# A change to a kernel

A Trainium2 kernel in raw Bass. Each change is traced through the code before it is run; then its result is given, and at the end why.

## The inputs

From the reference program:

~~~python
D_MODEL = 1024
BATCH = 1
SEQ = 128
DEPTH = 1
DEC_BATCH = 1
DEC_SEQ = 128
PAST_LEN = 128
GRID_W = 64
D_S5 = 768
S5_H = 16
N_S5_GROUPS = D_S5 // S5_H
S5_STATE = 64
D_FNET = D_MODEL - D_S5
N_FNET_GROUPS = 4
FNET_GW = D_FNET // N_FNET_GROUPS
N_EXPERTS = 32
TOP_K = 4
D_FF = D_MODEL
SWIGLU_LIMIT = 7.0
SWIGLU_ALPHA = 1.702
RMS_EPS = 1e-6
DT_MIN = 1e-3
DT_MAX = 1e-1
POS_TEMP = 10000.0
kernel_name = 'hymba_s5_fnet_moe_diffusion_step'
_drawn_inputs = setup_inputs
def setup_inputs(seed: int = 0) -> dict:
    key = jax.random.key(seed)
    ks = jax.random.split(key, 32)
    f32 = jnp.float32
    def nrm(k, shape, scale):
        return scale * jax.random.normal(k, shape, f32)
    G, P, H, E, D = N_S5_GROUPS, S5_STATE, S5_H, N_EXPERTS, D_MODEL
    lam_im = jnp.broadcast_to(jnp.pi * jnp.arange(P, dtype=f32), (DEPTH, 2, G, P)) + nrm(ks[7], (DEPTH, 2, G, P), 0.01)
    return {
        'x_prompt': nrm(ks[0], (BATCH, SEQ, D), 1.0),
        'x_sample': nrm(ks[1], (DEC_BATCH, DEC_SEQ, D), 1.0),
        'c': nrm(ks[2], (DEC_BATCH, D), 1.0),
        'state_s5_re': nrm(ks[3], (DEC_BATCH, DEPTH, 2, G, P), 0.3),
        'state_s5_im': nrm(ks[4], (DEC_BATCH, DEPTH, 2, G, P), 0.3),
        'c_ctx': nrm(ks[5], (D,), 1.0),
        'w_ada': nrm(ks[6], (DEPTH, D, 6 * D), D ** -0.5),
        'b_ada': nrm(ks[8], (DEPTH, 6 * D), 0.01),
        'norm1_g': 1.0 + nrm(ks[9], (DEPTH, D), 0.02),
        'w_in': nrm(ks[10], (DEPTH, D, D), D ** -0.5),
        's5_lam_re': -0.5 + nrm(ks[11], (DEPTH, 2, G, P), 0.01),
        's5_lam_im': lam_im,
        's5_log_dt': jax.random.uniform(ks[12], (DEPTH, 2, G), f32, math.log(DT_MIN), math.log(DT_MAX)),
        's5_b_re': nrm(ks[13], (DEPTH, 2, G, P, H), (2 * H) ** -0.5),
        's5_b_im': nrm(ks[14], (DEPTH, 2, G, P, H), (2 * H) ** -0.5),
        's5_c_re': nrm(ks[15], (DEPTH, 2, G, H, P), (2 * P) ** -0.5),
        's5_c_im': nrm(ks[16], (DEPTH, 2, G, H, P), (2 * P) ** -0.5),
        's5_d': nrm(ks[17], (DEPTH, D_S5), 1.0),
        's5_w_glu': nrm(ks[18], (DEPTH, D_S5, D_S5), D_S5 ** -0.5),
        'w_fnet': nrm(ks[19], (DEPTH, N_FNET_GROUPS, FNET_GW, FNET_GW), FNET_GW ** -0.5),
        'w_out': nrm(ks[20], (DEPTH, D, D), D ** -0.5),
        'norm2_g': 1.0 + nrm(ks[21], (DEPTH, D), 0.02),
        'w_router': nrm(ks[22], (DEPTH, D, E), D ** -0.5),
        'b_router': nrm(ks[23], (DEPTH, E), 0.01),
        'w_gate': nrm(ks[24], (DEPTH, E, D, D_FF), D ** -0.5),
        'b_gate': nrm(ks[25], (DEPTH, E, D_FF), 0.01),
        'w_up': nrm(ks[26], (DEPTH, E, D, D_FF), D ** -0.5),
        'b_up': nrm(ks[27], (DEPTH, E, D_FF), 0.01),
        'w_down': nrm(ks[28], (DEPTH, E, D_FF, D), D_FF ** -0.5),
        'b_down': nrm(ks[29], (DEPTH, E, D), 0.01),
        'norm_f_g': 1.0 + nrm(ks[30], (D,), 0.02),
    }
def setup_inputs(seed=0):
    import zlib
    import numpy as np
    out = dict(_drawn_inputs(seed))
    spreads = {}
    factors = {'s5_lam_re': 3.835,
     'b_router': 3.139,
     'b_gate': 8.0,
     'b_up': 8.0,
     'b_down': 8.0,
     'norm_f_g': 2.764}
    for name, (base, spread) in spreads.items():
        noise = np.random.default_rng([zlib.crc32(name.encode()), seed]).standard_normal(out[name].shape)
        drawn = base * np.exp(spread * noise) if base else spread * noise
        out[name] = __import__('jax').numpy.asarray(drawn.astype(out[name].dtype))
    for name, factor in factors.items():
        out[name] = (out[name] * factor).astype(out[name].dtype)
    return out
~~~

## The kernel

This version passes the check below. Parts that the changes do not touch are left out, as marked.

~~~python
import math
from contextlib import ExitStack
import numpy as np
import concourse.bass as bass
from concourse import mybir
F32 = mybir.dt.float32
BF16 = mybir.dt.bfloat16
I32 = mybir.dt.int32
ALU = mybir.AluOpType
ACT = mybir.ActivationFunctionType
AX = mybir.AxisListType
P = 128
D = 1024
# ... lines 14 to 22 left out
NCT = DS5 // P
TC = 2 * NC
NE = 32
SL_ = 32
NR = NE + 4 * 2 * L // SL_
NRT = NR + 1
HALF = 512
QU = D // 4
MODW = 256
EPS = 1e-6
# ... lines 33 to 37 left out
NSLOT = 12
# ... lines 39 to 45 left out
CW = _w
# ... lines 47 to 60 left out
    tt = CH * (r % NC) + r // NC
# ... lines 62 to 92 left out
def laid_out(x):
# ... lines 94 to 107 left out
    w_ada = x['w_ada'][0].reshape(2, 4, P, 6, D).transpose(3, 0, 2, 1, 4).reshape(6, 2, P, 4 * D)
    w_glu = channel_rows(channel_rows(x['s5_w_glu'][0]).T).T
    w_out = np.concatenate([channel_rows(x['w_out'][0][:DS5]), x['w_out'][0][DS5:]])
    biases = np.concatenate([x['b_gate'][0], x['b_up'][0], x['b_down'][0]], axis=1)
    down = x['w_down'].reshape(1, NE, 4, P, 2, D).transpose(0, 1, 3, 2, 4, 5).reshape(1, NE, D, D)
    return [("constants", constant_tile(x['w_fnet'])), ("positions", position_table()),
            ("tokens", token_rows(x['x_prompt'][0], x['x_sample'][0])), ("params", params), ("b", bt), ("c", ct),
            ("rows", rows), ("skip", skip.reshape(2, HS, NP * HS)), ("w_ada", w_ada), ("w_in5", by_partition(x['w_in'][0][:, :DS5], KD)),
            ("w_inf", by_partition(x['w_in'][0][:, DS5:], KD)),
# ... lines 117 to 123 stand in the diff
    with ctx:
        BASE = 128 + SCRATCH
        SLOT = 4 * D * 4
        RING = BASE
        A_OFF = RING + 3 * SLOT
# ... lines 129 to 133 left out
        X_OFF = RING + 11 * SLOT
        HT_OFF = X_OFF + 8192
        F_OFF = RING + NSLOT * SLOT
        def at(name, off, shape, dt=F32):
            n = int(np.prod(shape[1:])) * (2 if dt == BF16 else 4)
            assert off + n <= 229344, name
            return nc.alloc_sbuf_tensor_at(name, shape, dt, offset=off)
        ring = [at(f"ring{i}", RING + i * SLOT, [P, 4, D]) for i in range(NSLOT)]
        HOME = (((9, 10), (5, 6), (3, 4)), ((7, 8), (1, 2), (11, 0)))
# ... lines 143 to 156 left out
        zT = at("zT", A_OFF, [P, NCT, 256])
# ... lines 158 to 169 left out
        x_tok = at("x_tok", X_OFF, [P, 2, D])
# ... lines 171 to 184 left out
        CO = F_OFF + 8192 + 6144
        cst = at("cst", CO, [P, CW])
        CB = CO + _C["triu"][0] * 4
        otmp = at("otmp", CO + _C["ccbd"][0] * 4, [P, HALF])
        selT = at("selT", CB, [P, 2 * P])
# ... lines 190 to 194 left out
        MD = CO + CW * 4
        mod = at("mod", MD, [P, 6 * MODW])
# ... lines 197 to 201 left out
        ys = at("ys", MD + 4096, [P, QU])
# ... lines 203 to 207 left out
        GA = MD + 6 * MODW * 4
# ... lines 209 to 216 left out
        rank = at("rank", GA + 1344, [P, 2, NE])
        comb = at("comb", GA + 1600, [P, 2, NE])
        r1c = at("r1c", GA + 1856, [P, 8])
        cnt = at("cnt", GA + 1888, [NE, 8])
        cmp = at("cmp", GA + 1920, [NE, 68])
        tbl = at("tbl", GA + 2208, [1, 168], I32)
        brt_f = at("brt_f", GA + 3008, [1, 68])
        full_rounds = at("full_rounds", GA + 3296, [NE, 8])
        rsm = at("rsm", GA + 3328, [P, 2, 2])
# ... lines 226 to 243 stand in the diff
                S[name] = ctx.enter_context(nc.semaphore(name))
            return S[name]
        N_T = 10
# ... lines 247 to 253 stand in the diff
            first[n_] = len(bank_of)
            for i_ in range(k_ if isinstance(k_, int) else len(k_)):
                b_ = len(bank_of) % NB if isinstance(k_, int) else k_[i_]
                bank_of.append(b_)
                turn_of.append(uses[b_])
                uses[b_] += 1
        bank_full = sem("bank_full")
        bank_drained = [sem(f"bank_drained{b}") for b in range(8)]
        def bank(stage, i=0):
            return ps[:, bank_of[first[stage] + i], :]
        def claim(pe, stage, i=0):
            n = first[stage] + i
            if turn_of[n]:
                pe.wait_ge(bank_drained[bank_of[n]], turn_of[n])
            return bank(stage, i)
        def filled(eng, stage, i=0):
            eng.wait_ge(bank_full, first[stage] + i + 1)
            return bank(stage, i)
        def drained(ins, stage, i=0):
            ins.then_inc(bank_drained[bank_of[first[stage] + i]], 1)
# ... lines 274 to 280 stand in the diff
        EARLY = (((1, 0), 0), ((1, 1), 1), ((0, 0), 2), ((0, 1), SPARE), ((2, 0), 2), ((2, 1), 0), ((3, 0), 2), ((3, 1), 0),
                 ((4, 0), 2), ((4, 1), 1), ((5, 0), 0), ((5, 1), 2))
        early_home, early_turn, seen = {}, {}, [0] * 4
# ... lines 284 to 294 left out
        def mod_bank(j):
            b, col = ((5, 0), (7, 0), (6, 0), (6, 1), (7, 0), (5, 0))[j]
            return ps[:, b, col * MODW:(col + 1) * MODW]
        block = ctx.enter_context(nc.Block())
        def tok_rows(j, s):
            b = (j % 2) * 64 + s * 32
            return slice(b, b + 32), j // 2
        def store_tokens(eng, j):
            for s, t in ((0, y_prompt), (1, y_sample)):
                rows, tau = tok_rows(j, s)
# ... lines 305 to 310 stand in the diff
            a, b = HOME[turn][m]
            return b != a + 1
        def tile_of(turn, m, k):
            a, b = HOME[turn][m]
            return (ring[a] if k < 4 else ring[b])[:, k % 4] if apart(turn, m) else pairs[a][:, k]
# ... lines 316 to 326 left out
        def _(sp):
            def load(dst, src, s):
                sp.dma_start(dst, src).then_inc(sem(s), 16)
            def early(unit):
                h, turn = early_home[unit], early_turn[unit]
                if turn:
                    sp.wait_ge(early_used[h], turn)
# ... lines 334 to 378 left out
            load(braw[:, :, :].rearrange("p n d -> p (n d)"), biases, "braw_in")
            for i in (1, 2):
                sp.wait_ge(early_used[i], seen[i])
            load(wout[:, :, :].rearrange("p k c -> p (k c)"), w_out, "wout_in")
            def prefetch(e, m):
                load_matrix(W3[m][0, e], e, m)
            def load_matrix(w, turn, m):
                a, b = HOME[turn][m]
                sp.dma_start(pairs[a][:, :, :].rearrange("p k c -> p (k c)"), whole(w)).then_inc(unit_in[turn][m], 16)
# ... lines 388 to 398 stand in the diff
                load(rb[32 * b:32 * b + 32, :, :].rearrange("p n d -> p (n d)"),
                     mods_dram[b % 2:b % 2 + 1, 0:3, :].rearrange("s j d -> s (j d)").broadcast_to([32, 3 * D]), "rb_in")
            sp.wait_ge(bank_full, first["y"] + 3)
            prefetch(0, 0)
            sp.wait_ge(sem("bias_ready"), 1)
            sp.wait_ge(bank_full, first["zT"] + 3)
            prefetch(0, 1)
# ... lines 406 to 418 stand in the diff
            load_half(w_down[0, 1], 1, 1)
# ... lines 420 to 426 stand in the diff
                    for m in range(2):
                        sp.wait_ge(unit_used[m], done)
                        load_matrix(W3[m][0, bass.ds(e, 1)].rearrange("e f c -> (e f) c"), turn, m)
                    down = w_down[0, bass.ds(e, 1)].rearrange("e f c -> (e f) c")
                    if turn == 0:
                        sp.wait_ge(unit_used[3], done)
                        load_matrix(down, turn, 2)
                    else:
# ... lines 435 to 446 stand in the diff
            sp.wait_ge(sem("y_out"), 16 * 8)
        def loc_out(copy, b, i, d):
            kb, r, g2 = i // 4, i // 2 % 2, i % 2
            at0, rows = g2 * G + 16 * kb, slice(64 * d, 64 * d + 64)
            chunks = b[rows].rearrange("p (c x) -> p c x", x=16)
            return copy(SL[rows, 1:NC + 1, r, at0:at0 + 16], chunks[:, ::-1, :] if d else chunks)
        def uc_out(copy, b, tau, n, jj):
            return copy(uc[:, 24 * n:24 * n + 24, 2 * tau + jj, :],
# ... lines 455 to 458 left out
        def one_stream(a, s):
            return a.rearrange("p (a s c) -> p a s c", s=2, c=NC)[:, :, s, :]
# ... lines 461 to 466 left out
        def _(pool):
            pool.memset(mod[:, :], 0.0).then_inc(sem("cleared"), 1)
# ... lines 469 to 483 left out
            pool.wait_ge(sem("mod_sums"), 3)
# ... lines 485 to 487 left out
            for s in range(2):
                pool.tensor_tensor(wrs[:, :, s, :], wrt[:, :, :], modT2[:, 1, :, s].unsqueeze(2).broadcast_to([P, KD, NE]),
                                   ALU.mult).then_inc(sem("wrs_ready"), 1)
            pool.wait_ge(sem("rb_in"), 16 * 4)
            for tau in range(2):
                pool.wait_ge(sem("x2_ready"), 2 * tau + 2)
                if tau:
                    pool.wait_ge(sem("h2_ready"), 2)
                pool.tensor_tensor(h_mid[:, :], x_tok[:, tau, :], rb[:, 2, :], ALU.mult).then_inc(sem("hg_ready"), 1)
# ... lines 497 to 504 left out
        def _(pe):
            ident = C("ident")
# ... lines 507 to 509 left out
            def full(ins):
                ins.then_inc(bank_full, 1)
            def mod_half(j, b_):
                out = mod_bank(j)
                w = early_wait(pe, (j, b_))
                for k in range(4):
                    kk = 4 * b_ + k
                    for q in range(4):
                        ins = pe.matmul(out[32 * q:32 * q + 32, :], cs[:, 2 * kk:2 * kk + 32],
                                        w[:, k, q * MODW:(q + 1) * MODW], start=(kk == 0), stop=(kk == 7 and j < 2),
                                        skip_group_check=True)
                ins.then_inc(early_used[early_home[j, b_]], 1)
                if b_ == 0:
                    return
                if j < 2:
                    pe.wait_ge(early_used[early_home[j, b_]], early_turn[j, b_] + 1)
# ... lines 526 to 594 left out
            pe.wait_ge(bank_drained[6], 1)
# ... lines 596 to 679 left out
            pe.wait_ge(sem("mod_sums"), 3)
            pe.wait_ge(sem("gs2_ready"), 1)
            turn_rows(ps[:, 7, 0:256], 3)
            turn_rows(ps[:, 7, 256:512], 4).then_inc(sem("mT_full"), 1)
# ... lines 684 to 693 left out
            pe.matmul(ps[0:2, 6, 0:NE], C("ones", slice(0, 1))[:, 0:2], brt[:, :], start=False, stop=True,
                      skip_group_check=True).then_inc(sem("lgr_full"), 1)
            pe.wait_ge(sem("wglu_in"), 16)
            pe.wait_ge(sem("zT_ready"), 3)
            for i in range(3):
                b = claim(pe, "glu", i)
                for t in range(2):
                    ct = 2 * i + t
                    for k in range(NCT):
                        ins = pe.matmul(b[:, t * 256:(t + 1) * 256], wglu[:, k, ct * P:(ct + 1) * P], zT[:, k, :],
                                        start=(k == 0), stop=(k == NCT - 1))
                full(ins)
                if i == 1:
# ... lines 707 to 712 stand in the diff
                for k in ks:
                    ins = pe.matmul(b, ycT[:, k, tau * P:(tau + 1) * P], wout[:, k, dh * HALF:(dh + 1) * HALF],
                                    start=(k == first_k), stop=(k == last_k), skip_group_check=True)
                return ins
            def turn_x2(b, tau, i):
                for n in range(4):
                    kt = 4 * i + n
                    ins = tr(b[:, n * P:(n + 1) * P], x_tok[:, tau, kt * P:(kt + 1) * P])
                full(ins)
# ... lines 722 to 734 left out
            pe.wait_ge(sem("mod_sums"), 4)
            pe.wait_ge(sem("lgc_ready"), 1)
            pe.wait_ge(sem("x2_ready"), 2)
# ... lines 738 to 741 left out
            pe.wait_ge(sem("wrs_ready"), 2)
# ... lines 743 to 745 left out
            full(logits(b, 0, 1))
            project_out(o3, 1, 1, range(2, 6), None, None)
            pe.wait_ge(sem("x2_ready"), 3)
            turn_x2(claim(pe, "xT1"), 1, 0)
            full(project_out(o3, 1, 1, range(6, 8), None, KD - 1))
            pe.wait_ge(sem("xT_ready"), 3)
            b = claim(pe, "lg1")
            logits(b, 1, 0)
            pe.wait_ge(sem("x2_ready"), 4)
# ... lines 755 to 760 stand in the diff
                    for dq in range(4):
                        ins = pe.matmul(pX[32 * dq:32 * dq + 32, :], sel[:, tau, :],
                                        h2[:, tau, dq * QU:(dq + 1) * QU], start=(tau == 0), stop=(tau == 1),
                                        skip_group_check=True)
# ... lines 765 to 784 left out
            b = claim(pe, "tb")
            pe.matmul(b[0:1, 0:NRT], C("ones", slice(0, NE))[:, 0:1], cmp[:, 0:NRT], start=True, stop=True)
            pe.matmul(b[0:1, NRT:2 * NRT], cnt[:, 1:2], cmp[:, 0:NRT], start=True, stop=True)
            pe.matmul(b[0:1, 2 * NRT + NE:2 * NRT + NE + 1], cnt[:, 1:2], C("ones", slice(0, NE))[:, 0:1], start=True, stop=True)
            full(pe.matmul(b[0:1, 2 * NRT:2 * NRT + NE], cnt[:, 1:2], C("triu", slice(0, NE))[:, 0:NE],
                           start=True, stop=True))
            turn_x(0)
            pe.wait_ge(sem("tables"), 1)
# ... lines 793 to 811 stand in the diff
                    for k in range(KD):
                        if k == 0:
                            pe.wait_ge(unit_in[turn][m], 16 * pair + 16)
                        for fq in range(4):
                            ins = pe.matmul(out[32 * fq:32 * fq + 32, :], XT[:, k % 2, (k // 2) * 32:(k // 2) * 32 + 32],
                                            tile_of(turn, m, k)[:, fq * QU:(fq + 1) * QU], start=False,
                                            stop=(k == KD - 1), skip_group_check=True)
                    ins.then_inc(unit_used[m], 1)
                    if m == 0:
                        gather(R + 1)
                scatter(R - 1)
                for dq in range(4):
                    ins = pe.matmul(pY[32 * dq:32 * dq + 32, :], selb[:, :], bias3[:, 2, dq * QU:(dq + 1) * QU],
                                    start=True, stop=False, skip_group_check=True)
                ins.then_inc(sem("selb_free"), 1)
                pe.wait_ge(sem("act_ready"), R + 1)
                for n in range(2):
                    ins = tr(pA[:, n * P:(n + 1) * P], acts[:, n::2])
                ins.then_inc(sem("act_turned"), 1)
                turn_x(R + 1)
                pe.wait_ge(sem("selw_ready"), R + 1)
                for tau in range(2):
                    ins = tr(pS[:, tau * P:(tau + 1) * P], selw[:, tau, :, :].rearrange("p a b -> p (a b)"))
# ... lines 835 to 841 stand in the diff
                                        tile_of(turn, 2, k)[:, dq * QU:(dq + 1) * QU], start=False, stop=(k == KD - 1),
                                        skip_group_check=True)
                    if k % 4 == 3:
                        ins.then_inc(unit_used[2 + k // 4], 1)
# ... lines 846 to 859 stand in the diff
            def copy_signal(dst, src, stage, i, s):
                drained(act.copy(dst, src), stage, i)
                emptied(act, stage, i)
# ... lines 863 to 871 left out
            act.copy(P4[0:64, :, :, :], Ap[0:64, :, 3::-1, :]).then_inc(sem("P4_ready"), 1)
            act.copy(P4[64:128, :, :, :], Ap[64:128, :, 0:4, :]).then_inc(sem("P4_ready"), 1)
            copy_signal(cst[:, _C["ccbd"][0]:_C["ccbd"][0] + 512], filled(act, "m12"), "m12", 0, "m12_ready")
            act.copy(Aj[0:64, :, :, :], Ap[0:64, :, 1:5, :]).then_inc(sem("tables_laid"), 1)
            act.copy(Aj[64:128, :, :, :], Ap[64:128, :, 4:0:-1, :]).then_inc(sem("tables_laid"), 1)
# ... lines 877 to 880 left out
            act.copy(a4(0, 0), per_stream(Ap[:, 0, 4, :])).then_inc(sem("tables_laid"), 1)
            act.copy(a4(0, 1), per_stream(Ap[:, 0, 4, :])).then_inc(sem("tables_laid"), 1)
            act.copy(a4(1, 0), per_stream(Ap[:, 1, 4, :])).then_inc(sem("tables_laid"), 1)
            act.mul(a4(1, 1), per_stream(Ap[:, 1, 4, :]), -1.0).then_inc(sem("tables_laid"), 1)
            act.wait_ge(sem("pos_added"), 1)
            for tau in range(2):
                act.activation(h_tok[:, tau, :], x_tok[:, tau, :], ACT.Square, scale=D ** -0.5, accum_out=ss[:, tau:tau + 1])\
                    .then_inc(sem("ss_ready"), 1)
            act.wait_ge(sem("ss_ready"), 2)
            act.activation(ss[:, 4:6], ss[:, 0:2], ACT.Sqrt, bias=EPS).then_inc(sem("rms_ready"), 1)
            act.wait_ge(sem("rs_ready"), 1)
            for tau in range(2):
                act.mul(h_tok[:, tau, :], x_tok[:, tau, :], ss[:, 6 + tau:7 + tau]).then_inc(sem("h_ready"), 1)
            def gt_out(r, stage, i, at):
                b = filled(act, stage, i)
                drained(act.copy(GT[:, r, 4 * at:4 * at + 4, :], b.rearrange("p (k x) -> p k x", x=P)), stage, i)
# ... lines 897 to 902 left out
            for k in (0, 1, 4, 5):
                b = filled(act, "hT", k // 2)[:, (k % 2) * 256:(k % 2 + 1) * 256]
                for s in range(2):
                    act.activation(one_stream(hT[:, k, :], s), one_stream(b, s), ACT.Identity, scale=modT1[:, 0, k, s:s + 1],
                                   bias=modT1[:, 1, k, s:s + 1]).then_inc(sem("hT_act"), 1)
                if k % 2 == 1:
                    act.wait_ge(sem("hT_act"), 4 * (k // 4 + 1))
                    act.sem_inc(bank_drained[bank_of[first["hT"] + k // 2]], 1)
            def uc_halves(n):
                for tau in range(2):
                    b = filled(act, f"u{n}", tau)
                    uc_out(act.copy, b, tau, n, 0).then_inc(sem("uc_ready"), 1)
                    drained(uc_out(act.copy, b, tau, n, 1), f"u{n}", tau)
# ... lines 916 to 925 left out
            act.copy(bb[fwd, :, :, 0, :], gm[fwd, :, :, 3, :]).then_inc(sem("bb_laid"), 1)
            act.copy(bb[bwd, :, :, 1, :], gm[bwd, :, :, 0, :]).then_inc(sem("bb_laid"), 1)
            act.copy(bb[fwd, 0, :, 2, :], gm[fwd, 0, :, 3, :]).then_inc(sem("bb_laid"), 1)
            act.copy(bb[bwd, 0, :, 2, :], gm[bwd, 0, :, 0, :]).then_inc(sem("bb_laid"), 1)
            act.mul(bb[fwd, 1, :, 2, :], gm[fwd, 1, :, 3, :], -1.0).then_inc(sem("bb_laid"), 1)
            act.mul(bb[bwd, 1, :, 2, :], gm[bwd, 1, :, 0, :], -1.0).then_inc(sem("bb_laid"), 1)
# ... lines 932 to 937 left out
            for i in range(12):
                loc_out(act.copy, filled(act, "loc", i), i, 0).then_inc(sem("loc_ready_act"), 1)
            def mod_sum(j):
                act.wait_ge(sem("mod_filled"), max(j, 3) + 1)
                act.activation(mod[:, j * MODW:(j + 1) * MODW], mod_bank(j), ACT.Identity, bias=1.0 if j == 4 else 0.0)\
                    .then_inc(sem("mod_sums"), 1)
# ... lines 944 to 948 left out
            drained(ins, "uf")
            emptied(act, "uf")
            act.sem_inc(sem("ufT_ready"), 1)
            def lay_states(t, halves=(0, 1)):
                act.wait_ge(sem("state"), t + 3)
                for d in halves:
                    state_rows(act.copy, t, d).then_inc(sem("states_laid"), 1)
# ... lines 956 to 976 left out
            for kb in range(3):
                b = filled(act, "y", kb)
                drained(act.activation(Zg[:, kb, :, :].rearrange("p j (k h) -> p k j h", h=HS),
# ... lines 980 to 991 left out
            for kb in range(3):
                b = filled(act, "zT", kb)
                drained(zt_out(act.copy, b, kb), "zT", kb)
                emptied(act, "zT", kb)
                act.sem_inc(sem("zT_ready"), 1)
            act.copy(lgr[:, NE:NE + 2], C("eye", slice(0, 2))[:, 0:2]).then_inc(sem("lgr_ready"), 1)
            act.wait_ge(sem("lgr_full"), 1)
            act.copy(lgr[:, 0:NE], ps[0:2, 6, 0:NE]).then_inc(sem("lgr_ready"), 1)
            for i in range(3):
                if i == 2:
                    act.wait_ge(sem("lgc_full"), 1)
                    act.copy(lgc[:, :], ps[:, 6, 256:256 + NE + 2]).then_inc(sem("lgc_ready"), 1)
                b = filled(act, "glu", i)
                drained(act.activation(ycT[:, 2 * i:2 * i + 2, :], b.rearrange("p (t x) -> p t x", x=256), ACT.Sigmoid),
# ... lines 1006 to 1011 stand in the diff
                for g2 in range(2):
                    act.dma_start(t.rearrange("a b d (k g) p -> (a b g) k d p", g=2)[g2],
                                  fso[NP * g2:NP * g2 + NP, r, :].rearrange("k (d p) -> k d p", d=2))\
                        .then_inc(sem("state_out"), 16)
            def norm2(tau):
                act.wait_ge(sem("x2_ready"), 2 * tau + 2)
                act.activation(h2[:, tau, :], x_tok[:, tau, :], ACT.Square, scale=D ** -0.5, accum_out=ss[:, tau:tau + 1])\
                    .then_inc(sem("ss_ready"), 1)
                act.wait_ge(sem("ss_ready"), 3 + tau)
                act.activation(ss[:, 4 + tau:5 + tau], ss[:, tau:tau + 1], ACT.Sqrt, bias=EPS).then_inc(sem("rms_ready"), 1)
            def scale_row(tau):
                act.wait_ge(sem("hg_ready"), tau + 1)
                act.wait_ge(sem("rs_ready"), tau + 2)
                act.mul(h_mid[:, :], h_mid[:, :], ss[:, 6 + tau:7 + tau]).then_inc(sem("hr_ready"), 1)
            norm2(0)
            scale_row(0)
            for tau, i, stage, n in ((0, 0, "xT0", 0), (0, 1, "xT0", 1), (1, 0, "xT1", 0)):
                b = filled(act, stage, n)
                copy_signal(hT[:, 4 * i:4 * i + 4, tau * P:(tau + 1) * P], b.rearrange("p (k x) -> p k x", x=P),
                            stage, n, "xT_ready")
            norm2(1)
# ... lines 1033 to 1042 stand in the diff
            empty_x(0)
            act.wait_ge(sem("tables"), 1)
            total = act.value_load(tbl[0:1, 2 * NRT + NE:2 * NRT + NE + 1], min_val=NE, max_val=NR)
            with act.Fori(0, total) as R:
                act.wait_ge(sem("gcl_ready"), R + 1)
# ... lines 1048 to 1064 stand in the diff
            act.wait_ge(sem("state_out"), 64)
        @block.vector
        def _(dve):
            n_ = [0]
            def link(ins):
                n_[0] += 1
                ins.then_inc(sem("dve_chain"), 1)
                dve.wait_ge(sem("dve_chain"), n_[0])
            def tt(o, a, b_, op):
                link(dve.tensor_tensor(o, a, b_, op))
# ... lines 1075 to 1146 left out
            dve.wait_ge(sem("rms_ready"), 1)
            link(dve.reciprocal(ss[:, 6:8], ss[:, 4:6]))
            dve.sem_inc(sem("rs_ready"), 1)
# ... lines 1150 to 1159 left out
            dve.sem_inc(bank_drained[bank_of[first["m1T"]]], 1)
            for k in (2, 3, 6, 7):
                b = filled(dve, "hT", k // 2)[:, (k % 2) * 256:(k % 2 + 1) * 256]
                for s in range(2):
                    dve.tensor_scalar(one_stream(hT[:, k, :], s), one_stream(b, s), modT1[:, 0, k, s:s + 1],
                                      modT1[:, 1, k, s:s + 1], ALU.mult, ALU.add).then_inc(sem("hT_dve"), 1)
                if k % 2 == 1:
                    dve.wait_ge(sem("hT_dve"), 4 * (k // 4 + 1))
                    dve.sem_inc(bank_drained[bank_of[first["hT"] + k // 2]], 1)
# ... lines 1169 to 1193 left out
            for i in range(12):
                link(loc_out(dve.tensor_copy, filled(dve, "loc", i), i, 1))
                dve.wait_ge(sem("loc_ready_act"), i + 1)
                dve.sem_inc(bank_drained[bank_of[first["loc"] + i]], 1)
            def both(step):
                return SL[:, step, :, :]
            for step in range(NC):
# ... lines 1201 to 1203 left out
                dve.tensor_tensor(both(step + 1), both(step + 1), scan_p[:, :, :], ALU.add).then_inc(sem("state"), 1)
# ... lines 1205 to 1221 left out
            def residual(tau, dh, stage, i=0):
# ... lines 1223 to 1225 left out
                dve.sem_inc(bank_drained[bank_of[first[stage] + i]], 1)
                tt(x_tok[:, tau, h], x_tok[:, tau, h], otmp[:, :], ALU.add)
                dve.sem_inc(sem("x2_ready"), 1)
            def scales(tau):
                dve.wait_ge(sem("rms_ready"), 2 + tau)
                link(dve.reciprocal(ss[:, 6 + tau:7 + tau], ss[:, 4 + tau:5 + tau]))
                dve.sem_inc(sem("rs_ready"), 1)
                tt(rsm[:, tau, :], lgc[:, NE:NE + 2], ss[:, 6 + tau:7 + tau].broadcast_to([P, 2]), ALU.mult)
            def logits(tau):
# ... lines 1235 to 1239 left out
                dve.sem_inc(bank_drained[bank_of[first[f"lg{tau}"]]], 1)
# ... lines 1241 to 1250 left out
            dve.sem_inc(bank_drained[bank_of[first["xT2"]]], 1)
# ... lines 1252 to 1276 left out
            dve.sem_inc(bank_drained[bank_of[first["rk"]]], 1)
# ... lines 1278 to 1284 left out
            dve.sem_inc(bank_drained[bank_of[first["cu"]]], 1)
            link(dve.tensor_scalar(cmp[:, 0:NRT], C("iota", slice(0, NE))[:, 0:NRT], cnt[:, 4:5], None, ALU.is_ge))
            dve.sem_inc(sem("cmp_ready"), 1)
            def bias_row(e):
                dve.tensor_copy(selb[:, :], cst[0:96, bass.ds(e + _C["eye"][0], 1)].broadcast_to([96, SL_]))\
                    .then_inc(sem("selb_ready"), 1)
            bias_row(0)
            dve.memset(ys[:, :], 0.0).then_inc(sem("ys_ready"), 1)
            b = filled(dve, "tb")
            link(dve.tensor_scalar(tbl[:, 0:NRT], b[0:1, 0:NRT], float(NE - 1), None, ALU.min))
            tt(brt_f[:, 0:NRT], C("iota", slice(0, 1))[:, 0:NRT], b[0:1, NRT:2 * NRT], ALU.subtract)
            link(dve.tensor_scalar(tbl[:, NRT:2 * NRT], brt_f[:, 0:NRT], float(SL_), None, ALU.mult))
# ... lines 1297 to 1303 stand in the diff
            lo = _C["iota"][0]
            def expert_of(r):
                e = dve.value_load(tbl[0:1, bass.ds(r, 1)], min_val=0, max_val=NE - 1)
# ... lines 1307 to 1314 left out
            def select_weighted(r):
                e, slots = expert_of(r)
                for tau in range(2):
                    ins = dve.tensor_scalar(selw[:, tau, :, :], slots.unsqueeze(1).broadcast_to([P, 4, SL_]),
# ... lines 1319 to 1324 stand in the diff
                select_weighted(R)
                dve.wait_ge(unit_used[0], R + 1)
                dve.tensor_scalar(gcl[:, :], pG, 7.0, None, ALU.min).then_inc(sem("gcl_ready"), 1)
                dve.wait_ge(unit_used[1], R + 1)
                dve.tensor_scalar(upc[:, :], pU, 7.0, -7.0, ALU.min, ALU.max).then_inc(sem("upc_ready"), 1)
                dve.wait_ge(sem("upc_ready"), R + 1)
                dve.wait_ge(sem("gcl_ready"), R + 1)
                dve.scalar_tensor_tensor(out=upc[:, :], in0=upc[:, :], scalar=1.0, in1=gcl[:, :], op0=ALU.add,
                                         op1=ALU.mult).then_inc(sem("glin_ready"), 1)
                dve.wait_ge(sem("glin_ready"), R + 1)
                dve.wait_ge(sem("sgm_ready"), R + 1)
                dve.tensor_tensor(acts[:, :], upc[:, :], sgm[:, :], ALU.mult).then_inc(sem("act_ready"), 1)
                dve.wait_ge(sem("selb_free"), R + 1)
                bias_row(e1)
                dve.wait_ge(sem("act_turned"), R + 1)
# ... lines 1340 to 1361 stand in the diff
    from concourse.bass_utils import run_bass_kernel_spmd
    nc = bacc.Bacc("TRN2", target_bir_lowering=False, num_devices=1, dynamic_dma_scratch_size=SCRATCH)
    arrays, args = {}, []
    for name, a in laid_out({k: np.asarray(v) for k, v in inputs.items()}):
        a = np.ascontiguousarray(a)
        arrays[f"in_{name}"] = a
        args.append(nc.dram_tensor(f"in_{name}", a.shape, mybir.dt.from_np(a.dtype), kind="ExternalInput").ap())
# ... lines 1369 to 1373 left out
~~~

## The check

Each version is built for the chip and then run in the instruction-level simulator with its race detector on. The run must end, and the outputs must be finite and agree with the reference within bounds. A version can fail by a data race, a semaphore race, a deadlock, NaN or inf, wrong values, a read of memory that it has not written, or a refusal by the build. The simulator fills memory that was never written with NaN and refuses most reads of bytes that still belong to an earlier tile. The race detector takes semaphore waits and drains, with what follows from them, as order. Queue order serves between TensorE's matmuls and transposes, except in the row-tile case below; on another engine it does not order a compute instruction's write after an earlier compute instruction's read, whatever the distance. It also counts as data races, when nothing orders them, two engines on one PSUM bank and 32-partition quadrant, reads included; two matmuls from different row tiles of one tiling mode into one bank and quadrant; and two Pool instructions in which different Q7 cores both read or both write the same 16 partitions, the cores being counted from each operand's start partition. A wait on an engine's compute instruction covers its earlier compute instructions. Most reads of SBUF or PSUM bytes last written under another tensor's name are refused, padding included.

## Change 1, to the kernel above

~~~diff
--- before.py
+++ after.py
@@ -117,7 +117,7 @@
             ("w_glu", by_partition(w_glu, NCT)), ("w_out", by_partition(w_out, KD)),
             ("biases", np.tile(biases, (3, 1))), ("w_router", by_partition(x['w_router'][0], KD)),
             ("b_router", x['b_router']), ("w_gate", x['w_gate']), ("w_up", x['w_up']), ("w_down", down),
-            ("norm_f_g", x['norm_f_g'])]
+            ("norm_f_g", np.tile(x['norm_f_g'], (P, 1)))]
 def build(nc, cst_d, pos_d, x_d, params_d, b_d, c_d, rows_d, skip_d, w_ada, w_in5, w_inf, w_glu, w_out, biases, w_router,
           b_router, w_gate, w_up, w_down, norm_f_g, y_prompt, y_sample, new_re, new_im):
     ctx = ExitStack()
@@ -226,18 +226,18 @@
         cs = at("cs", GA + 3584, [P, 46])
         ss = at("ss", GA + 3584 + 192, [P, 8])
         wrt = at("wrt", GA + 3584 + 224, [P, KD, NE])
-        END = RING + HOME[0][0][0] * SLOT
-        x_end = at("x_end", END, [P, 2, D])
-        g2s = at("g2s", END + 8192, [P, D])
-        gfs = at("gfs", END + 12288, [P, D])
+        gate2 = (at("gate2_ctx", MD + 5 * 1024, [P, QU]), at("gate2_lat", GA + 3584 + 224, [P, QU]))
+        g2x = at("g2x", GA, [P, QU])
+        slot_w = at("slot_w", GA + 1024, [P, 2])
+        slot_s = at("slot_s", GA + 1056, [P, 2])
+        gfs = at("gfs", RING + HOME[0][0][0] * SLOT, [P, D])
         yo = at("yo", RING + SLOT, [P, 2, D])
         sq_end = at("sq_end", RING + SLOT + 8192, [P, D])
         def C(name, rows=slice(None)):
             a, b = _C[name]
             return cst[rows, a:b]
         ps = ctx.enter_context(nc.psum_tensor("ps", [P, 8, HALF], F32))
-        x_dram = nc.dram_tensor("x_between", [P, 2 * D], F32, kind="Internal").ap()
-        mods_dram = nc.dram_tensor("mod_rows_kept", [2, 4, D], F32, kind="Internal").ap()
+        mods_dram = nc.dram_tensor("mod_rows_kept", [2, 3, D], F32, kind="Internal").ap()
         S = {}
         def sem(name):
             if name not in S:
@@ -247,7 +247,7 @@
         NB = 5
         STAGES = (("m12", 1), ("hT", 4), ("gt0", (6, 0)), ("m1T", (7,)), ("u0", (0, 1)), ("gt0b", (2, 3, 4, 5)), ("gt1", 6),
                   ("u1", 2), ("U", 3), ("loc", 12), ("uf", 1), ("Z", 2), ("K", 4), ("yf", 1), ("y", 3), ("fin", 1),
-                  ("zT", 3), ("glu", (2, 3, 4)), ("o", (0, 1, 2)), ("xT0", (5, 6)), ("lg0", (4,)), ("xT1", (5,)),
+                  ("zT", 3), ("glu", (2, 3, 4)), ("g2", (7,)), ("o", (0, 1, 2)), ("xT0", (5, 6)), ("lg0", (4,)), ("xT1", (5,)),
                   ("o3", (3,)), ("xT2", (6,)), ("lg1", (7,)), ("rk", (5,)), ("cu", (7,)), ("tb", (4,)))
         first, bank_of, turn_of, uses = {}, [], [], [0] * 8
         for n_, k_ in STAGES:
@@ -274,7 +274,9 @@
         def emptied(eng, stage, i=0):
             n = first[stage] + i
             eng.wait_ge(bank_drained[bank_of[n]], turn_of[n] + 1)
-        OUT = [[ps[:, dq, tau * QU:(tau + 1) * QU] for dq in range(4)] for tau in range(2)]
+        OUT = [[ps[:, 2 * tau + dq // 2, dq % 2 * QU:(dq % 2 + 1) * QU] for dq in range(4)] for tau in range(2)]
+        def out_tokens(tau):
+            return ps[:, 2 * tau:2 * tau + 2, :].rearrange("p b x -> p (b x)")
         pG, pU, pX, pY = (ps[:, b, 0:QU] for b in (4, 5, 6, 7))
         pA, pS, pT = (ps[:, b, QU:2 * QU] for b in (4, 5, 6))
         SPARE = 3
@@ -305,6 +307,8 @@
                 eng.dma_start(t[0].rearrange("(c j) d -> j c d", j=CH)[j], yo[rows, tau, :]).then_inc(sem("y_out"), 16)
         W3 = (w_gate, w_up, w_down)
         UNITS = ("gate", "up", "down", "down_end")
+        LAST = NE // 2 - 1
+        last_in = [sem(f"last_expert_row{k}_in") for k in range(4)]
         unit_in = [[sem(f"{turn}_expert_{u}_in") for u in UNITS] for turn in ("even", "odd")]
         unit_used = [sem(f"expert_{u}_used") for u in UNITS]
         def apart(turn, m):
@@ -388,11 +392,11 @@
             def load_half(w, turn, b):
                 sp.dma_start(ring[HOME[turn][2][b]][:, :, :].rearrange("p k c -> p (k c)"), half(w, b))\
                     .then_inc(unit_in[turn][2 + b], 16)
-            sp.wait_ge(sem("mod_sums"), 4)
+            sp.wait_ge(sem("mod_sums"), 3)
             sp.wait_ge(sem("gs2_ready"), 1)
             for s in range(2):
                 load(mods_dram[s].rearrange("j (q i) -> q j i", q=4),
-                     mod[s:P:32, 2 * MODW:6 * MODW].rearrange("q (j i) -> q j i", j=4), "mods_out")
+                     mod[s:P:32, 2 * MODW:5 * MODW].rearrange("q (j i) -> q j i", j=3), "mods_out")
             sp.wait_ge(early_used[0], seen[0])
             sp.wait_ge(sem("mods_out"), 16 * 2)
             for b in range(4):
@@ -406,13 +410,10 @@
             sp.wait_ge(sem("yc_ready"), 3)
             prefetch(0, 2)
             prefetch(1, 0)
-            sp.wait_ge(sem("x2_ready"), 2)
-            load(x_dram[:, 0:D], x_tok[:, 0, :], "kept")
             sp.wait_ge(bank_full, first["o3"] + 1)
             prefetch(1, 1)
             sp.wait_ge(sem("x2_ready"), 4)
-            load(x_dram[:, D:2 * D], x_tok[:, 1, :], "kept")
-            sp.wait_ge(sem("kept"), 16 * 2)
+            sp.wait_ge(sem("x2_seeded"), 1)
             sp.wait_ge(bank_full, first["lg1"] + 1)
             sp.wait_ge(sem("h2_ready"), 4)
             load_half(w_down[0, 1], 1, 0)
@@ -420,7 +421,7 @@
             def rounds_before(e):
                 return sp.value_load(tbl[0:1, bass.ds(e + 2 * NRT, 1)], min_val=1, max_val=NR)
             sp.wait_ge(sem("tables"), 1)
-            with sp.Fori(1, NE // 2) as pair:
+            with sp.Fori(1, LAST) as pair:
                 for turn in range(2):
                     e = 2 * pair + turn
                     done = rounds_before(e - 1)
@@ -435,12 +436,25 @@
                         for b in range(2):
                             sp.wait_ge(unit_used[2 + b], done)
                             load_half(down, turn, b)
-            done = rounds_before(NE - 1)
-            sp.wait_ge(unit_used[0], done)
-            for b in range(4):
-                load(g2s[32 * b:32 * b + 32, :], mods_dram[b % 2:b % 2 + 1, 3, :].broadcast_to([32, D]), "gate2_back")
-            load(x_end[:, :, :].rearrange("p t d -> p (t d)"), x_dram, "x_back")
-            load(gfs[:, :], norm_f_g.rearrange("(a d) -> a d", a=1).broadcast_to([P, D]), "gainf_back")
+            done = rounds_before(NE - 3)
+            for m in range(2):
+                sp.wait_ge(unit_used[m], done)
+                load_matrix(W3[m][0, NE - 2], 0, m)
+            sp.wait_ge(unit_used[3], done)
+            load_matrix(w_down[0, NE - 2], 0, 2)
+            done = rounds_before(NE - 2)
+            for m in range(2):
+                sp.wait_ge(unit_used[m], done)
+                load_matrix(W3[m][0, NE - 1], 1, m)
+            sp.wait_ge(unit_used[2], done)
+            load_half(w_down[0, NE - 1], 1, 0)
+            sp.wait_ge(unit_used[0], rounds_before(NE - 1))
+            load(gfs[:, :], norm_f_g, "gainf_in")
+            sp.wait_ge(unit_used[3], done)
+            for k in range(4):
+                sp.dma_start(ring[HOME[1][2][1]][:, k, :],
+                             w_down[0, NE - 1].rearrange("(p b k) c -> b p k c", p=P, b=2)[1][:, k, :])\
+                    .then_inc(last_in[k], 16)
             sp.wait_ge(sem("y_ready"), 1)
             for j in (0, 1):
                 store_tokens(sp, j)
@@ -707,6 +721,14 @@
                     pe.wait_ge(sem("lgr_ready"), 2)
                     pe.matmul(ps[:, 6, 256:256 + NE + 2], C("ssel", slice(0, 2)), lgr[:, :], start=True, stop=True)\
                         .then_inc(sem("lgc_full"), 1)
+            pe.wait_ge(sem("mod_sums"), 4)
+            b = claim(pe, "g2")
+            for st in range(2):
+                for q in range(4):
+                    one_row = ident[:, 32 * q + st:32 * q + st + 1].broadcast_to([P, 32])
+                    ins = pe.matmul(b[32 * q:32 * q + 32, st * QU:(st + 1) * QU], one_row, mod[:, 5 * MODW:6 * MODW],
+                                    start=True, stop=True, skip_group_check=True)
+            full(ins)
             pe.wait_ge(sem("wout_in"), 16)
             pe.wait_ge(sem("yf_ready"), 1)
             def project_out(b, tau, dh, ks, first_k, last_k):
@@ -755,6 +777,11 @@
             turn_x2(claim(pe, "xT2"), 1, 1)
             pe.wait_ge(sem("xT_ready"), 4)
             full(logits(b, 1, 1))
+            for b_ in range(4):
+                pe.wait_ge(bank_drained[b_], uses[b_])
+                ins = pe.matmul(ps[:, b_, :], ident, x_tok[:, b_ // 2, b_ % 2 * HALF:(b_ % 2 + 1) * HALF],
+                                start=True, stop=False, skip_group_check=True)
+            ins.then_inc(sem("x2_seeded"), 1)
             def gather(r):
                 pe.wait_ge(sem("sel_ready"), r + 1)
                 for tau in range(2):
@@ -793,19 +820,20 @@
             total = pe.value_load(tbl[0:1, 2 * NRT + NE:2 * NRT + NE + 1], min_val=NE, max_val=NR)
             def scatter(r):
                 pe.wait_ge(sem("ys_ready"), r + 2)
-                pe.wait_ge(sem("selT_ready"), r + 2)
-                for tau in range(2):
-                    for dq in range(4):
+                pe.wait_ge(sem("selT_ready"), 2 * r + 4)
+                for turn in range(2):
+                    for dq in (0, 2, 1, 3):
+                        tau = (dq + turn) % 2
                         rows = slice(32 * dq, 32 * dq + 32)
                         ins = pe.matmul(OUT[tau][dq], selT[rows, tau * P:(tau + 1) * P], ys[rows, :],
                                         start=False, stop=False, skip_group_check=True)
                 ins.then_inc(sem("scattered"), 1)
-            def expert_round(R, pair, turn):
+            def expert_round(R, pair, turn, last=False):
                 pe.wait_ge(sem("XT_ready"), R + 1)
                 pe.wait_ge(sem("selb_ready"), R + 1)
                 for m, out in ((0, pG), (1, pU)):
                     if m == 1:
-                        pe.wait_ge(sem("selT_ready"), R + 1)
+                        pe.wait_ge(sem("selT_ready"), 2 * R + 2)
                     for fq in range(4):
                         pe.matmul(out[32 * fq:32 * fq + 32, :], selb[:, :], bias3[:, m, fq * QU:(fq + 1) * QU],
                                   start=True, stop=False, skip_group_check=True)
@@ -835,7 +863,9 @@
                 ins.then_inc(sem("sel_turned"), 1)
                 pe.wait_ge(sem("actT_ready"), R + 1)
                 for k in range(KD):
-                    if k == 0 or k == 4 and apart(turn, 2):
+                    if last and k > 3:
+                        pe.wait_ge(last_in[k - 4], 16)
+                    elif k == 0 or k == 4 and apart(turn, 2):
                         pe.wait_ge(unit_in[turn][2 + k // 4], 16 * pair + 16)
                     for dq in range(4):
                         ins = pe.matmul(pY[32 * dq:32 * dq + 32, :], actT[:, k % 2, (k // 2) * 32:(k // 2) * 32 + 32],
@@ -846,14 +876,17 @@
             for bb_ in range(8):
                 if uses[bb_]:
                     pe.wait_ge(bank_drained[bb_], uses[bb_])
-            pe.wait_ge(sem("out_cleared"), 4)
             def round_start(e):
                 return pe.value_load(tbl[0:1, bass.ds(e + 2 * NRT, 1)], min_val=0, max_val=NR)
-            with pe.Fori(0, NE // 2) as pair:
+            with pe.Fori(0, LAST) as pair:
                 for turn in range(2):
                     e = 2 * pair + turn
                     with pe.Fori(round_start(e), round_start(e + 1)) as R:
                         expert_round(R, pair, turn)
+            with pe.Fori(round_start(NE - 2), round_start(NE - 1)) as R:
+                expert_round(R, LAST, 0)
+            with pe.Fori(round_start(NE - 1), round_start(NE)) as R:
+                expert_round(R, LAST, 1, last=True)
             scatter(total - 1)
         @block.scalar
         def _(act):
@@ -1006,6 +1039,12 @@
                         "glu", i)
                 emptied(act, "glu", i)
                 act.sem_inc(sem("sg_ready"), 1)
+            act.wait_ge(sem("wrs_ready"), 2)
+            b = filled(act, "g2")
+            act.copy(gate2[0][:, :], b[:, 0:QU]).then_inc(sem("gate2_ready"), 1)
+            drained(act.copy(gate2[1][:, :], b[:, QU:2 * QU]), "g2")
+            emptied(act, "g2")
+            act.sem_inc(sem("gate2_ready"), 1)
             act.activation(ss[:, 2:3], ss[:, 4:5], ACT.Sqrt)
             act.wait_ge(sem("fso_ready"), 1)
             for r, t in ((0, new_re), (1, new_im)):
@@ -1033,10 +1072,6 @@
             scale_row(1)
             act.wait_ge(sem("lmax_ready"), 1)
             act.activation(ex[:, :, :], eq[0][:, :, :], ACT.Exp).then_inc(sem("ex_ready"), 1)
-            for b_ in range(4):
-                act.wait_ge(bank_drained[b_], uses[b_])
-                act.mul(ps[:, b_, :].rearrange("p (a x) -> p a x", x=P), C("ident").unsqueeze(1).broadcast_to([P, 4, P]), 0.0)\
-                    .then_inc(sem("out_cleared"), 1)
             def empty_x(r):
                 act.wait_ge(sem("gathered"), r + 1)
                 act.copy(Xs[:, :], pX).then_inc(sem("Xs_ready"), 1)
@@ -1048,17 +1083,21 @@
                 act.activation(sgm[:, :], gcl[:, :], ACT.Sigmoid, scale=1.702).then_inc(sem("sgm_ready"), 1)
                 empty_x(R + 1)
                 act.wait_ge(sem("sel_turned"), R + 1)
-                act.copy(selT[:, :], pS).then_inc(sem("selT_ready"), 1)
-                act.wait_ge(unit_used[3], R + 1)
-                act.copy(ys[:, :], pY).then_inc(sem("ys_ready"), 1)
+                for st in range(2):
+                    act.activation(one_stream(selT[:, :], st), one_stream(pS, st), ACT.Identity,
+                                   accum_out=slot_w[:, st:st + 1]).then_inc(sem("selT_ready"), 1)
             act.activation(ss[:, 2:3], ss[:, 6:7], ACT.Sqrt)
+            act.wait_ge(sem("scattered"), total + 1)
             for tau in range(2):
-                act.wait_ge(sem("x3_ready"), tau + 1)
-                act.activation(sq_end[:, :], x_end[:, tau, :], ACT.Square, scale=D ** -0.5, accum_out=ss[:, tau:tau + 1])\
-                    .then_inc(sem("ss_ready"), 1)
-                act.wait_ge(sem("ss_ready"), 5 + tau)
-                act.activation(ss[:, 4 + tau:5 + tau], ss[:, tau:tau + 1], ACT.Sqrt, bias=EPS).then_inc(sem("rms_ready"), 1)
-            act.wait_ge(sem("y_ready"), 2)
+                if tau:
+                    act.wait_ge(sem("xg_ready"), 1)
+                act.activation(sq_end[:, :], out_tokens(tau), ACT.Square, scale=D ** -0.5, accum_out=ss[:, tau:tau + 1])                    .then_inc(sem("ss_ready"), 1)
+            act.wait_ge(sem("ss_ready"), 6)
+            act.activation(ss[:, 4:6], ss[:, 0:2], ACT.Sqrt, bias=EPS).then_inc(sem("rms_ready"), 1)
+            act.wait_ge(sem("rs_ready"), 4)
+            act.wait_ge(sem("xg_ready"), 2)
+            act.mul(yo[:, 1, :], yo[:, 1, :], ss[:, 7:8]).then_inc(sem("y1_ready"), 1)
+            act.wait_ge(sem("y1_ready"), 1)
             for j in (2, 3):
                 store_tokens(act, j)
             act.wait_ge(sem("y_out"), 16 * 8)
@@ -1297,7 +1336,7 @@
             link(dve.tensor_copy(tbl[:, 2 * NRT:2 * NRT + 1 + NE], b[0:1, 2 * NRT:2 * NRT + 1 + NE]))
             dve.sem_inc(bank_drained[bank_of[first["tb"]]], 1)
             dve.sem_inc(sem("tables"), 1)
-            dve.memset(selT[:, :], 0.0).then_inc(sem("selT_ready"), 1)
+            dve.memset(selT[:, :], 0.0).then_inc(sem("selT_ready"), 2)
             dve.wait_ge(sem("X_turned"), 1)
             dve.tensor_copy(XT[:, :, :], pT.rearrange("p (n x) -> p n x", x=P)).then_inc(sem("XT_ready"), 1)
             total = dve.value_load(tbl[0:1, 2 * NRT + NE:2 * NRT + NE + 1], min_val=NE, max_val=NR)
@@ -1319,6 +1358,7 @@
                                             rank[:, tau, bass.ds(e, 1)], comb[:, tau, bass.ds(e, 1)],
                                             ALU.is_equal, ALU.mult)
                 ins.then_inc(sem("selw_ready"), 1)
+            dve.wait_ge(sem("gate2_ready"), 2)
             with dve.Fori(0, total) as R:
                 dve.wait_ge(sem("gathered"), R + 1)
                 e1 = select(R + 1)
@@ -1340,22 +1380,28 @@
                 dve.tensor_copy(actT[:, :, :], pA.rearrange("p (n x) -> p n x", x=P)).then_inc(sem("actT_ready"), 1)
                 dve.wait_ge(sem("X_turned"), R + 2)
                 dve.tensor_copy(XT[:, :, :], pT.rearrange("p (n x) -> p n x", x=P)).then_inc(sem("XT_ready"), 1)
-                dve.wait_ge(sem("sel_turned"), R + 1)
+                dve.wait_ge(sem("selT_ready"), 2 * R + 4)
+                dve.tensor_scalar(slot_s[:, :], slot_w[:, :], 0.0, None, ALU.is_gt).then_inc(sem("slot_s_ready"), 1)
+                dve.wait_ge(sem("slot_s_ready"), R + 1)
+                dve.tensor_scalar(g2x[:, :], gate2[0][:, :], slot_s[:, 0:1], None, ALU.mult).then_inc(sem("g2x_ready"), 1)
+                dve.wait_ge(sem("g2x_ready"), 2 * R + 1)
+                dve.scalar_tensor_tensor(out=g2x[:, :], in0=gate2[1][:, :], scalar=slot_s[:, 1:2], in1=g2x[:, :],
+                                         op0=ALU.mult, op1=ALU.add).then_inc(sem("g2x_ready"), 1)
+                dve.wait_ge(sem("g2x_ready"), 2 * R + 2)
+                dve.wait_ge(unit_used[3], R + 1)
+                dve.tensor_tensor(ys[:, :], pY, g2x[:, :], ALU.mult).then_inc(sem("ys_ready"), 1)
             dve.wait_ge(sem("scattered"), total + 1)
-            dve.wait_ge(sem("gate2_back"), 16 * 4)
-            for tau in range(2):
-                o = yo[:, tau, :].rearrange("p (q c) -> p q c", q=4)
-                tt(o, ps[:, 0:4, tau * QU:(tau + 1) * QU], g2s[:, :].rearrange("p (q c) -> p q c", q=4), ALU.mult)
-                dve.wait_ge(sem("x_back"), 16)
-                tt(x_end[:, tau, :], x_end[:, tau, :], yo[:, tau, :], ALU.add)
-                dve.sem_inc(sem("x3_ready"), 1)
-            dve.wait_ge(sem("gainf_back"), 16)
-            for tau in range(2):
-                dve.wait_ge(sem("rms_ready"), 4 + tau)
-                link(dve.reciprocal(ss[:, 6 + tau:7 + tau], ss[:, 4 + tau:5 + tau]))
-                link(dve.scalar_tensor_tensor(out=yo[:, tau, :], in0=x_end[:, tau, :], scalar=ss[:, 6 + tau:7 + tau],
-                                              in1=gfs[:, :], op0=ALU.mult, op1=ALU.mult))
-                dve.sem_inc(sem("y_ready"), 1)
+            dve.wait_ge(sem("gainf_in"), 16)
+            for tau in (1, 0):
+                if tau == 0:
+                    dve.wait_ge(sem("ss_ready"), 5)
+                dve.tensor_tensor(yo[:, tau, :], out_tokens(tau), gfs[:, :], ALU.mult).then_inc(sem("xg_ready"), 1)
+            dve.wait_ge(sem("rms_ready"), 4)
+            link(dve.reciprocal(ss[:, 6:8], ss[:, 4:6]))
+            dve.sem_inc(sem("rs_ready"), 1)
+            dve.wait_ge(sem("xg_ready"), 2)
+            link(dve.tensor_scalar(yo[:, 0, :], yo[:, 0, :], ss[:, 6:7], None, ALU.mult))
+            dve.sem_inc(sem("y_ready"), 1)
 _OUTS = [(1, L, D), (1, L, D), (1, 1, 2, G, ST), (1, 1, 2, G, ST)]
 def kernel(**inputs):
     import concourse.bacc as bacc
~~~

### Trace

1. The hunks, in order.
- Host: `norm_f_g` is tiled to [128, 1024].
- SBUF: `x_end` and `g2s` go. New are `gate2_ctx` (MD+5120), `gate2_lat` (over `wrt`), `g2x` (GA), `slot_w` (GA+1024) and `slot_s` (GA+1056). `mods_dram` has 3 rows.
- A stage `g2` on bank 7 is added. `OUT[tau][dq]` becomes bank 2·tau+dq//2, column half dq%2.
- SP: `last_in` semaphores, the `mod_sums` wait goes from 4 to 3, the `kept` stores are replaced by an `x2_seeded` wait, and the last pair of experts is peeled.
- PE: `g2` matmuls, identity seeding of banks 0-3, a new scatter order, new `selT_ready` counts, peeled rounds.
- ACT: gate2 copies, the clearing of banks 0-3 is removed, `selT` copies gain `accum_out`, new tail.
- DVE: `selT_ready` +2, the `g2x` chain, the `ys` write moves here, new tail.

2. Stage `g2`. The PE waits `mod_sums` ≥ 4, which the passing code also waits for later. `claim` waits `bank_drained[7]` ≥ 1 (stage `m1T`). Bank 7 also holds `mod_bank(4)` and the `turn_rows(ps[:, 7, ...])` output signalled by `mT_full`. `mod_sums` ≥ 4 covers the ACT read of the former. The reader of the `mT_full` data is in lines left out. ACT drains `g2` once, and `lg1` takes turn 2 through the `turn_of` count. The stationary `one_row` is a step-0 broadcast with K=128 and M=32, output at partition 32q. All these matmuls use the full row range, so no row tiles differ.

3. `gate2_ctx` aliases `mod[:, 5*MODW:6*MODW]`, since MD+5·1024 is its first byte. The PE reads those bytes in `g2`, and ACT writes after `filled(act, "g2")`, so the write follows the read. `mods_out` now reads columns 2·MODW to 5·MODW, bytes 2048 to 5119, clear of it. `ys` covers MD+4096 to MD+5119, also clear. `gate2_lat` needs 1024 bytes and `wrt` is 8·32·4 = 1024 bytes. Pool's reads of `wrt` are covered by `act.wait_ge(sem("wrs_ready"), 2)`. Other readers of `wrt`, and earlier tenants of GA to GA+1063, are left out.

4. Seeding. Banks 0-3 are written after `pe.wait_ge(bank_drained[b_], uses[b_])`, each [128, 512] with `start=True`, which sets the written-bits for the whole bank. The scatters with `start=False` then add. Token layout: bank 2·tau + dq//2 and half dq%2 give columns dq·256 of `x_tok[:, tau]`, which matches `out_tokens`. The SP overwrite of `x_tok` (ring 11, `HOME[1][2][0]`) waits `x2_seeded`. The removed `kept` and `out_cleared` waits are both replaced.

5. Scatter: do two row tiles now write one bank? Each matmul has operands `selT[rows, ...]` and `ys[rows, :]` with `rows = slice(32*dq, 32*dq+32)`. So K=32, the row tile is dq, and the output spans all 128 partitions. In the old code bank = dq, so each bank had exactly one row tile. The new order runs as follows.
- turn 0: dq0 tau0 → bank 0; dq2 tau0 → bank 1; dq1 tau1 → bank 2; dq3 tau1 → bank 3.
- turn 1: dq0 tau1 → bank 2; dq2 tau1 → bank 3; dq1 tau0 → bank 0; dq3 tau0 → bank 1.

Bank 0 receives row tiles 0 and 1. Bank 2 receives row tile 1 (third matmul) and row tile 0 (fifth). Bank 3 receives row tiles 3 and 2, and bank 1 row tiles 2 and 3. All four quadrants are written each time, in the same 32-row tiling mode.

6. What orders those pairs? Between the eight matmuls there is no wait and no drain. The only waits are `ys_ready` and `selT_ready` before the first, and `scattered` is incremented on the last. The Trainium skill, PSUM — Partial Sum Buffer, states that different row tiles may not access one bank at the same time, even at disjoint columns, and that software must synchronise them. The check excludes row tiles from TensorE queue order. Could a chain through the same row tile give order? Take bank 2: dq1 tau1, then dq0 tau1. The later matmul follows dq0 tau0 in its own tile, and nothing links that to dq1. The interleaving only spaces the writes apart. This pair is unordered, and it first occurs in `scatter(R - 1)` at R=0, that is `scatter(-1)`.

7. Is `scatter(-1)` reached? It needs `ys_ready` ≥ 1 (the DVE memset) and `selT_ready` ≥ 2 (the memset, now +2). Before it, m=1 at R=0 waits `selT_ready` ≥ 2, which is met. `unit_in[0][m]` ≥ 16 comes from `prefetch(0, m)`. `prefetch(0,0)` and `prefetch(0,1)` need only `y` and `zT` fills. DVE's `gate2_ready` ≥ 2 comes from ACT after `wrs_ready` ≥ 2. Pool gives that after `mod_sums` ≥ 3 and before its `rb_in` wait, so no cycle appears. The round-0 scatter runs.

8. Semaphore counts in the loop. After round R, `selT_ready` = 2 + 2(R+1) = 2R+4. `scatter(r)` waits 2r+4 and DVE waits 2R+4, both full values. PE at m=1 waits 2R+2, the end of round R−1. `ys_ready` is R+2 after round R, and `scatter(R)` waits R+2. `g2x_ready` runs 2R+1, 2R+2. The DVE write of `ys` in round R waits `unit_used[3]` ≥ R+1, a PE instruction after `scatter(R-1)`, which covers the read. ACT's next `slot_w` write follows `gcl_ready` R+2 from DVE, later than the `slot_s` read. The `pY` bias write of round R+1 follows `scatter(R)`, which waited for the DVE read of `pY`. These close.

9. Peeled experts. LAST = 15. The loop runs pairs 1 to 14, leaving `unit_in` at 16·15 = 240. The peeled loads bring it to 256 = 16·15+16. For the last expert, k=4..7 wait `last_in[k-4]` ≥ 16 instead. `gfs` lands in ring 9 after `unit_used[0]` ≥ `rounds_before(31)`, when expert 30's gate rounds are done.

10. Tail. ACT squares tau 0 (banks 0-1) while DVE reads tau 1 (banks 2-3). ACT's tau 1 waits `xg_ready` ≥ 1 and DVE's tau 0 waits `ss_ready` ≥ 5, so the engines swap banks in order. `ss_ready` reaches 2+2+2 = 6, `rms_ready` 1+2+1 = 4, `rs_ready` 1+2+1 = 4. The two squares both write `sq_end` on ACT, separated by the `xg_ready` wait only; this is a possible later concern. SP stores j=0,1 (tau 0) after `y_ready`, and ACT stores tau 1 after `y1_ready`.

11. Weighing. The counts balance and no printed operand is clearly illegal. The unseen readers of bank 7, `wrt` and GA leave a possible earlier fault, which would most likely also be a race. The fault certain on every schedule is in steps 5 and 6: matmuls of different row tiles into one bank and quadrant with no wait between them, first met in `scatter(-1)` of round 0. The forecast is a data race of the PSUM bank kind.

Verdict before the run: it fails with a data race (chance of passing: 10 in 100).

### Result

The version failed with a data race.

~~~text
PsumBankConflict: PSUM bank conflict (core 0): PE WRITE(ps) and the earlier PE WRITE(ps) both use PSUM bank 2, partitions 0-31, and nothing orders them: the earlier instruction is PE instruction #943 and engine PE is only synchronized with PE instructions through #860. PSUM collision: two Tensor Engine matmuls from different row tiles (stationary operands at SBUF partitions 32 and 0, tiling mode 32x128) write the same PSUM bank quadrant (partitions 0-127 and 0-127) without ordering. The PE array runs different row tiles of one tiling mode concurrently; on trn2 this is NRT error 1004 (PSUM_COLLISION) at 4 or more fp32 columns per matmul and silently wrong sums at 1-2 columns.
Prior Instruction I-1576 :  PE Matmult out=[dt.float32@ps_set+1280:[[4096, 128], [1, 256]]] in=[dt.float32@ys_121_set+8192:[[256, 32], [1, 256]], dt.float32@selT_109_set+8320:[[256, 32], [1, 128]]] start_tensor_calc=False stop_tensor_calc=False tile_size=(32, 128) tile_position=(32, 0) 
Current Instruction I-1578 :  PE Matmult out=[dt.float32@ps_set+1024:[[4096, 128], [1, 256]]] in=[dt.float32@ys_121_set:[[256, 32], [1, 256]], dt.float32@selT_109_set+128:[[256, 32], [1, 128]]] start_tensor_calc=False stop_tensor_calc=False tile_size=(32, 128) tile_position=(0, 0) 
~~~

## Trying a fix

Steps 5 and 6 found this: I-1576 is dq1 tau1, I-1578 is dq0 tau1, both in bank 2, row tiles 32 and 0, with PE ordered only through #860. A completion wait between turns can supply order and keeps the `OUT` layout that the tail needs.

~~~diff
--- before.py
+++ after.py
@@ -823,4 +823,6 @@
                 pe.wait_ge(sem("selT_ready"), 2 * r + 4)
                 for turn in range(2):
+                    if turn:
+                        pe.wait_ge(sem("half_scattered"), r + 2)
                     for dq in (0, 2, 1, 3):
                         tau = (dq + turn) % 2
@@ -828,5 +830,5 @@
                         ins = pe.matmul(OUT[tau][dq], selT[rows, tau * P:(tau + 1) * P], ys[rows, :],
                                         start=False, stop=False, skip_group_check=True)
-                ins.then_inc(sem("scattered"), 1)
+                    ins.then_inc(sem("scattered" if turn else "half_scattered"), 1)
             def expert_round(R, pair, turn, last=False):
                 pe.wait_ge(sem("XT_ready"), R + 1)
~~~

Each turn gives its four row tiles four different banks, and the wait orders turn 1 after turn 0. Its count r + 2 is 1 for `scatter(-1)` and total + 1 at the end. Successive scatters are ordered through `unit_used[3]` and `ys_ready`. The remaining risk is a hidden fault: the unseen tenants under `g2x`, or the two writes of `sq_end`. A pass is more likely than not. Chance of passing: 77 in 100.

The patched version failed with a data race.

~~~text
RaceCondition: Single-core race (core 0)
WRITE(sq_end_154) without proper synchronization with prior op WRITE(sq_end_154) which is Activation instruction #334, but this WRITE is only synchronized with Activation instructions through #332.
Prior Instruction I-2570 : ACT Activation wait:S[scattered]>=R[Activation_tmp_2567] out=[dt.float32@sq_end_154_set:[[1024, 128], [1, 1024]], dt.float32@ss_145_set:[[8, 128], [1, 1]]] in=[dt.float32@ps_set:[[4096, 128], [1, 1024]], 0, 0.03125, 0] func=ActivationFunctionType.Square  update:S[ss_ready]++1
Current Instruction I-2572 : ACT Activation wait:S[xg_ready]>=1 out=[dt.float32@sq_end_154_set:[[1024, 128], [1, 1024]], dt.float32@ss_145_set+1:[[8, 128], [1, 1]]] in=[dt.float32@ps_set+1024:[[4096, 128], [1, 1024]], 0, 0.03125, 0] func=ActivationFunctionType.Square  update:S[ss_ready]++1
~~~

### A second try, on top of the first

The run shows that the first fault is gone and that another one, which it hid, now shows. I-2570 and I-2572 are the two `ACT.Square` activations of the new tail, and both write all of `sq_end`. The second waits only for `xg_ready` ≥ 1, which DVE raises for tau 1 after its own waits for `scattered` and `gainf_in`. Neither wait rests on the first square, so ACT is synchronised through #332 and not through #334. The change dropped the old wait for `ss_ready` ≥ 5 + tau between the squares. The repair here is to supply the first square's completion. `ss_ready` is 2 before the loop's norms, 4 after `norm2(1)`, and 5 after the first square, so the second must wait for 5. Step 10 named this pair as a possible concern.

~~~diff
--- before.py
+++ after.py
@@ -1094,4 +1094,5 @@
                 if tau:
                     act.wait_ge(sem("xg_ready"), 1)
+                    act.wait_ge(sem("ss_ready"), 5)
                 act.activation(sq_end[:, :], out_tokens(tau), ACT.Square, scale=D ** -0.5, accum_out=ss[:, tau:tau + 1])                    .then_inc(sem("ss_ready"), 1)
             act.wait_ge(sem("ss_ready"), 6)
~~~

The wait for 5 covers the first write of `sq_end` before the second starts. The sixth increment comes after both waits for 5, so no count is ambiguous, and the first square needs nothing from DVE's tau 1, so no cycle forms. The run already passed through the rounds. What remains is the last few instructions, whose `rms_ready`, `rs_ready`, `xg_ready` and `y1_ready` counts close, and the comparison of values. Chance of passing: 88 in 100.

The patched version passed the check.

The pass confirms both waits, but the patched version was not run on a chip. The first wait orders the matmuls of different row tiles. The second orders two writes of `sq_end`, which no printed line reads, and the two squares put their sums in different columns of `ss`. So the second wait meets the rule of the check and changes no value that the printed code uses. The patch gives up overlap between the turns of a scatter; the `OUT` layout and the split tail stay. Two phrases need correction. "The sixth increment comes after both waits for 5": only ACT's is certain, while DVE's is safe because the sixth is ordered after the fifth. "before the loop's norms": both `norm2` calls precede the loop.

## Why change 1 failed

The rule on row tiles comes from the message and from the Trainium skill, PSUM — Partial Sum Buffer, which agree. Before the change bank equalled dq, so each bank had one row tile.

The second fault has its own rule: as the second run shows, the check does not take ACT queue order as order between two writes of the same bytes, so the second needs a wait that covers the first. The old wait for `ss_ready` ≥ 5 + tau supplied it.

A chip would be harmed by the first fault: both sources give error 1004 at 4 or more fp32 columns, and these matmuls write 256 (not run on a chip).

The trace in hindsight. One detail of step 7 is false: the two prefetches do not need only the `y` and `zT` fills, since `prefetch(0, 1)` also stands behind `sp.wait_ge(sem("bias_ready"), 1)` and both follow the earlier SP waits such as `mods_out`. Its conclusion holds, as the run reached a scatter. Steps 5 and 6 decided the first fault, and step 6 named the reported pair. The message does not give the round; `scatter(-1)` is likely. Steps 2 and 3 rested on left-out readers of bank 7, `wrt` and GA; the patched version leaves those lines alone and passed, so the check found no fault there. Step 10's concern about the two squares writing `sq_end` was well founded: the second run reported it. Step 11 looked for a hidden fault at an earlier place, and it stood in the tail.

To carry over. When a change remaps the PSUM outputs of matmuls whose operands are 32-partition slices, list bank against row tile for every matmul. A bank and quadrant written by two row tiles of one tiling mode needs order from waits or a drain between the writes; disjoint columns or reordering the issue does not replace it. When a change replaces a wait between two writes of the same bytes on an engine other than TensorE, check that the waits or drains that remain still cover the first write.
